# A change to a kernel

A Trainium2 kernel in Tile. Each change is traced through the code before it is run; then its result is given, and at the end why.

## The inputs

From the reference program:

~~~python
D_MODEL = 1024
BATCH = 1
SEQ = 1024
DEPTH = 1
D_MIX = 1024
POOL_WINDOWS = (2, 4, 8, 16)
POOL_WIDTH = 512
POOL_GROUP = POOL_WIDTH // len(POOL_WINDOWS)
N_HEADS = 8
N_KV_HEADS = 2
HEAD_DIM = 64
ATTN_WIDTH = N_HEADS * HEAD_DIM
KV_WIDTH = N_KV_HEADS * HEAD_DIM
N_IDX_HEADS = 8
IDX_DIM = 64
TOPK_MAX = 256
ROPE_THETA = 10000.0
Q_BLOCK = 128
EPS = 1e-6
SPLITS = (POOL_WIDTH, POOL_WIDTH, ATTN_WIDTH, KV_WIDTH, KV_WIDTH, ATTN_WIDTH,
          N_IDX_HEADS * IDX_DIM, IDX_DIM, N_IDX_HEADS)
D_IN_PROJ = 2888
DEPTH_2 = 2
N_MIXERS = 2
EXPAND = 2
D_INNER = EXPAND * D_MODEL
GLA_HEADS = 4
GLA_KEY_DIM = D_MODEL // 2
GLA_DK = GLA_KEY_DIM // GLA_HEADS
GLA_DV = D_INNER // GLA_HEADS
GLA_GATE_RANK = 16
GLA_GATE_TAU = 16.0
GLA_CHUNK = 64
GLA_IN = 2 * GLA_KEY_DIM + 2 * D_INNER + GLA_GATE_RANK
S5_GROUP = 16
S5_GROUPS = D_INNER // S5_GROUP
S5_STATE = 64
S5_DT_MIN = 1e-3
S5_DT_MAX = 1e-1
S5_IN = 2 * D_INNER
N_GLA = (DEPTH_2 + 1) // 2
N_S5 = DEPTH_2 // 2
def setup_inputs(seed=0):
    out = dict(first_inputs(seed))
    for name, value in second_inputs(seed + 1).items():
        if name != "x":
            out[name + "_2"] = value
    return out
def setup_inputs(seed=0):
    import zlib
    import numpy as np
    out = dict(_drawn_inputs(seed))
    spreads = {}
    factors = {'b_ada': 4.151,
     'q_norm_w': 8.0,
     'k_norm_w': 8.0,
     'gla_norm_2': 5.698,
     'gla_head_gain_2': 36.222,
     's5_norm_2': 47.412,
     's5_lam_re_2': 64.0,
     's5_lam_im_2': 23.845,
     's5_log_dt_2': 26.487,
     's5_b_re_2': 42.552,
     's5_b_im_2': 42.296,
     's5_c_re_2': 42.152,
     's5_c_im_2': 42.688,
     's5_b_glu_2': 60.053,
     'final_norm_2': 31.843}
    for name, (base, spread) in spreads.items():
        noise = np.random.default_rng([zlib.crc32(name.encode()), seed]).standard_normal(out[name].shape)
        drawn = base * np.exp(spread * noise) if base else spread * noise
        out[name] = __import__('jax').numpy.asarray(drawn.astype(out[name].dtype))
    for name, factor in factors.items():
        out[name] = (out[name] * factor).astype(out[name].dtype)
    return out
~~~

## The kernel

This version passes the check below. Parts that the changes do not touch are left out, as marked.

~~~python
from collections import deque
from contextlib import ExitStack
import numpy as np
import concourse.bass as bass
import concourse.tile as tile
from concourse import mybir
from concourse.masks import make_identity
F = mybir.dt.float32
R = mybir.dt.float32r
I32 = mybir.dt.int32
I16 = mybir.dt.int16
U16 = mybir.dt.uint16
BF = mybir.dt.bfloat16
AF = mybir.ActivationFunctionType
OP = mybir.AluOpType
# ... lines 16 to 18 left out
S = 1024
D = 1024
P = 128
NST = S // P
# ... lines 23 to 27 left out
def f32(ap):
    return ap.bitcast(F)
def row_bcast(ap, n, parts=P):
    return bass.AP(tensor=ap.tensor, offset=ap.offset, ap=[[0, parts], [1, n]])
class WStream:
    RING = 6
# ... lines 34 to 39 left out
        self.tiles = {}
# ... lines 41 to 45 left out
        self.gate = {}
        self.lo_of = {}
        self.hi_eng = ["act"]
        self.lo_eng = ["pool"]
    def put(self, kk, n, src, gate=None, lo=None):
        i = len(self.pieces)
        self.pieces.append((kk, n, src))
        if lo is not None:
            self.lo_of[i] = lo
        if gate is not None:
            self.gate[i] = gate
        return i
    def add(self, parts, kk, n):
        step = max(1, 1024 // n)
        ids = []
# ... lines 61 to 80 left out
    def pump(self, n=1):
        for _ in range(n):
            self.ahead()
            i = self.n_split
            if i >= self.n_dma or not (i in self.extra or i < self.released + self.RING):
                return
            kk, w, src = self.pieces[i]
            pool = self.extra.get(i, self.pool)
            hi = pool.tile([P, kk, w], R, name="whi")
            lo = pool.tile([P, kk, w], R, name="wlo")
            self.tiles[i] = (hi, lo)
            raw = self.raws.pop(i)
            self.n_split += 1
            if isinstance(src, tuple):
                for t, ap in zip((hi, lo), src):
                    self.g.nc.sync.dma_start(f32(t), ap)
                continue
            self.g.copy(self.hi_eng[i % len(self.hi_eng)], hi, raw)
            self.g.sub(self.lo_of.get(i, self.lo_eng[i % len(self.lo_eng)]), lo, raw, f32(hi))
        self.ahead()
    def take(self, ids):
        while self.n_split <= ids[-1]:
            n = self.n_split
            self.pump(1)
            assert self.n_split > n, "the ring is full"
        return [self.tiles[i] for i in ids]
# ... lines 107 to 109 left out
class G:
    def __init__(self, tc, A, ctx):
# ... lines 112 to 114 left out
        self.cst = ctx.enter_context(tc.tile_pool(name="cst", bufs=1))
        self.ps = ctx.enter_context(tc.tile_pool(name="ps", bufs=4, space=PSUM))
        self.psb = ctx.enter_context(tc.tile_pool(name="psb", bufs=2, space=PSUM))
        self.dram = ctx.enter_context(tc.tile_pool(name="dram", bufs=1, space=DRAM))
        self.ws = WStream(self, ctx)
    def bank(self):
        return self.ps.tile([P, 512], F, name="mm")
    def big(self):
        return self.psb.tile([P, 1024], F, name="big")
    def copy(self, eng, out, in_):
        nc = self.nc
        if eng == "act":
            nc.scalar.copy(out, in_)
        elif eng == "dve":
            nc.vector.tensor_copy(out, in_)
        else:
            nc.gpsimd.tensor_copy(out, in_)
    def tt(self, eng, out, a, b, op):
        e = self.nc.vector if eng == "dve" else self.nc.gpsimd
        e.tensor_tensor(out, a, b, op)
    def sub(self, eng, out, a, b):
        self.tt(eng, out, a, b, OP.subtract)
    def mm3(self, out, lhs, rhs, start, stop):
        nc = self.nc
        nc.tensor.matmul(out, lhsT=lhs[0], rhs=rhs[0], start=start, stop=False)
        nc.tensor.matmul(out, lhsT=lhs[0], rhs=rhs[1], start=False, stop=False)
        nc.tensor.matmul(out, lhsT=lhs[1], rhs=rhs[0], start=False, stop=stop)
    def rsqrt(self, pool, out, ssq, n, scale):
        nc = self.nc
        v = pool.tile([P, n], F, name=f"rs_v{n}", bufs=2 if n == 1 else 1)
        h = pool.tile([P, n], F, name=f"rs_h{n}", bufs=2 if n == 1 else 1)
        t = pool.tile([P, n], F, name=f"rs_t{n}", bufs=2 if n == 1 else 1)
        if n <= 4:
            nc.gpsimd.tensor_scalar(v, ssq, scale, EPS, op0=OP.mult, op1=OP.add)
            nc.gpsimd.tensor_tensor(h, v, self.mhalf[:, :n], OP.pow)
            nc.vector.tensor_tensor(t, h, h, OP.mult)
            nc.vector.tensor_tensor(t, t, v, OP.mult)
            nc.vector.scalar_tensor_tensor(t, t, -3.0, h, op0=OP.add, op1=OP.mult)
            nc.vector.tensor_scalar(out, t, -0.5, None, op0=OP.mult)
            return
        nc.vector.tensor_scalar(v, ssq, scale, EPS, op0=OP.mult, op1=OP.add)
        nc.vector.tensor_scalar(h.bitcast(I32), v.bitcast(I32), 1, None, op0=OP.logical_shift_right)
        nc.vector.tensor_scalar(out.bitcast(I32), h.bitcast(I32), -1.0, float(0x5F3759DF - 0x80000000),
                                op0=OP.mult, op1=OP.add)
        nc.vector.tensor_scalar(h, v, 0.5, None, op0=OP.mult)
        for _ in range(3):
            nc.vector.tensor_tensor(t, out, out, OP.mult)
            nc.vector.tensor_tensor(t, t, h, OP.mult)
            nc.vector.scalar_tensor_tensor(out, t, -1.5, out, op0=OP.add, op1=OP.mult)
# ... lines 164 to 168 left out
def load_vectors(g):
# ... lines 170 to 179 left out
    g.ident = g.cst.tile([P, P], F, name="ident")
# ... lines 181 to 185 left out
    ps = g.bank()
# ... lines 187 to 196 left out
    for half in range(2):
# ... lines 198 to 208 left out
def gemm_nat(g, hT, st, W, n, ps, rel=None):
# ... lines 210 to 219 left out
def gemm_tr(g, hT, half, W, c0, m, ps, rel=None):
# ... lines 221 to 236 left out
def block1(g, ctx_out):
    nc, tc, A, ws = g.nc, g.tc, g.A, g.ws
# ... lines 239 to 242 left out
    def pool(stack, name, bufs=1, side="left"):
        return stack.enter_context(tc.tile_pool(name=name, bufs=bufs, side=side, reuse_waits="tile"))
# ... lines 245 to 258 left out
    hpool = pool(hp, "b1h", side="right")
# ... lines 260 to 263 left out
    with ExitStack() as ph:
# ... lines 265 to 267 left out
        def load_x(i):
            nc.sync.dma_start(xn[:, 2 * i:2 * i + 2, :],
                              x[i * 256:(i + 1) * 256, :].rearrange("(t p) d -> p t d", p=P))
# ... lines 271 to 277 left out
        acc = sp.tile([P, 2 * D], F, name="acc")
# ... lines 279 to 285 left out
        def norm_x(half):
            sl = slice(half * 4, half * 4 + 4)
            for i in range(half * 4, half * 4 + 4):
                jk = sp.tile([P, D], BF, name="jk")
# ... lines 290 to 312 left out
        for half in range(2):
# ... lines 314 to 333 left out
    per = pool(bp, "b1per")
# ... lines 335 to 362 left out
    def norm_scale(pl, src, nh, dst, name):
        sq = pl.tile([P, nh, 64], F, name=name, bufs=1)
        nc.scalar.activation(sq, src, AF.Square)
        ss = pl.tile([P, nh], F, name=f"hss{nh}")
        nc.vector.tensor_reduce(ss, sq, axis=AX.X, op=OP.add)
# ... lines 368 to 382 left out
    W = ws.take(pk)
    for st in range(NST):
        ps = g.bank()
# ... lines 386 to 401 left out
    def key_index():
# ... lines 403 to 407 left out
        for half in range(2):
            hs = slice(half * 4, half * 4 + 4)
# ... lines 410 to 419 left out
    def keys():
        k3 = [kv[:, :, h * 64:h * 64 + 64] for h in range(2)]
        ss = sp.tile([P, 2, NST], F, name="kss", bufs=1)
# ... lines 423 to 453 left out
    def evac_qi(st, ps):
        t2 = sp.tile([P, 8, 64], F, name="qt2", bufs=1)
# ... lines 456 to 462 left out
    def tr_q(hl, dst, engs):
        ps = g.big()
        for i in range(8):
            nc.tensor.transpose(ps[:, i * P:(i + 1) * P].bitcast(R), hl[:, i].rearrange("p a b -> p (a b)"), g.identr)
        pv = ps.rearrange("p (h s) -> p h s", h=8)
# ... lines 468 to 488 left out
    W = ws.take(pqi)
# ... lines 490 to 494 left out
    for n in range(len(order) + 2):
        gs = gemm_steps(W, order[n], 512, ps := g.bank()) if n < len(order) else iter(())
# ... lines 497 to 509 left out
        for _ in gs:
# ... lines 511 to 516 left out
    for _ in kg:
# ... lines 518 to 524 left out
    def topk():
        th = tp.tile([P, 6], F, name="tkth")
        cnt = tp.tile([P, 6], F, name="tkc")
        above = tp.tile([P, 6], F, name="tka")
        inc = tp.tile([P, 6], F, name="tki")
        top = tp.tile([P, 6], F, name="tkh")
        jk = tp.tile([P, S], BF, name="tkg")
# ... lines 532 to 590 left out
        for _ in range(n):
# ... lines 592 to 609 left out
        nc.scalar.activation(m, a, AF.Copy, scale=1.0 / w)
# ... lines 611 to 615 left out
        for half in range(2):
# ... lines 617 to 623 left out
    for gi in (3, 2, 1, 0):
        W = ws.take(pug[gi])
# ... lines 626 to 645 left out
    def evac_q(st, ps):
        src = qpl.tile([P, 8, 64], F, name="qsrc")
        pv = ps.rearrange("p (h j) -> p h j", h=8)
# ... lines 649 to 652 left out
        t2 = qpl.tile([P, 8, 64], F, name="qt2")
# ... lines 654 to 663 left out
    W = ws.take(pq)
    ws.lo_eng = ["dve"]
    pend = deque()
    for st in range(NST):
        ps = g.bank()
# ... lines 669 to 674 left out
    W = ws.take(pga)
    ws.lo_eng = ["pool"]
    for st in range(NST):
        ps = g.bank()
# ... lines 679 to 686 left out
    for _ in tk_gen:
# ... lines 688 to 693 left out
    with ExitStack() as ph:
# ... lines 695 to 704 left out
        for c in range(4):
            cs = slice(c * 256, c * 256 + 256)
# ... lines 707 to 769 left out
        def values(i):
# ... lines 771 to 773 left out
            hs = slice(hp_ * 2, hp_ * 2 + 2)
# ... lines 775 to 789 left out
            def pv(j, pt):
# ... lines 791 to 823 left out
        def out_block(b):
# ... lines 825 to 844 left out
            rst = ap.tile([P, 1], F, name="rst")
# ... lines 846 to 849 left out
        def run(gens):
            gens = [ge for ge in gens if ge is not None]
# ... lines 852 to 868 left out
def pool_of(g, stack, name, bufs=1, side="left"):
    return stack.enter_context(g.tc.tile_pool(name=name, bufs=bufs, side=side, reuse_waits="tile"))
# ... lines 871 to 883 left out
def exp_exact(g, pl, out, x, w):
# ... lines 885 to 896 left out
    for i in range(1, 8):
        f *= i
        coefs.append(1.0 / f)
    horner(nc, out, r, coefs[::-1])
    nc.vector.tensor_scalar(m, n, -126.0, 127.0, op0=OP.max, op1=OP.min)
    nc.vector.tensor_tensor(n, n, m, OP.subtract)
# ... lines 903 to 906 left out
def sincos_exact(g, pl, sn, cs, x, w):
# ... lines 908 to 933 left out
    for out, one, other, step in ((sn, a, b, 0.0), (cs, b, a, 1.0)):
# ... lines 935 to 942 left out
def s5_tables(g):
    g.w_mat = g.dram.tile([P, P, P], F, name="w_mat")
    g.v_mat = g.dram.tile([2, P, P, P], F, name="v_mat")
    g.kp_d = g.dram.tile([P, 16, 240], F, name="kp_d")
    g.scan_d = g.dram.tile([2, P, P], F, name="scan_d")
def s5_prep(g, side):
    nc, A = g.nc, g.A
    NG, GQ, GN = 128, 32, 4
    whole = ExitStack()
    pl = pool_of(g, whole, "prep", side=side)
    part = ExitStack()
    pa = pool_of(g, part, "prepa", side=side)
# ... lines 955 to 980 left out
    cs = pa.tile([P, 64], F, name="cs")
    sincos_exact(g, pa, sn, cs, bb, 64)
# ... lines 983 to 987 left out
    nc.vector.tensor_tensor(Lr[:, 1, :], er, cs, OP.mult)
    nc.vector.tensor_tensor(Li[:, 1, :], er, sn, OP.mult)
    t1 = pa.tile([P, 4, 64], F, name="lt1")
    for m in (1, 2, 4):
# ... lines 992 to 996 left out
        nc.vector.tensor_tensor(t1[:, :m], ai, bi, OP.mult)
        nc.vector.tensor_tensor(outr, outr, t1[:, :m], OP.subtract)
        nc.vector.tensor_tensor(outi, ar, bi, OP.mult)
        nc.vector.tensor_tensor(t1[:, :m], ai, br, OP.mult)
        nc.vector.tensor_tensor(outi, outi, t1[:, :m], OP.add)
# ... lines 1002 to 1005 left out
    t2 = pa.tile([P, 64], F, name="lt2")
    nr = pa.tile([P, 64], F, name="nr")
    nc.vector.tensor_tensor(den, lre, lre, OP.mult)
    nc.vector.tensor_tensor(t2, lim, lim, OP.mult)
    nc.vector.tensor_tensor(den, den, t2, OP.add)
# ... lines 1011 to 1014 left out
    nc.vector.tensor_tensor(t2, Li[:, 1, :], lim, OP.mult)
    nc.vector.tensor_tensor(co[:, 0], co[:, 0], t2, OP.add)
# ... lines 1017 to 1019 left out
    nc.vector.tensor_tensor(t2, nr, lim, OP.mult)
    nc.vector.tensor_tensor(co[:, 3], co[:, 3], t2, OP.subtract)
# ... lines 1022 to 1025 left out
    ps = g.bank()
    for i in range(2):
        nc.tensor.transpose(ps[:, i * P:(i + 1) * P], co[:, 2 * i:2 * i + 2, :].rearrange("p a b -> p (a b)"), g.ident)
    nc.tensor.transpose(ps[0:16, 256:384], dnat, g.ident)
    nc.vector.tensor_copy(ctb, ps[:, 0:256].rearrange("p (a g) -> p a g", a=2))
    nc.vector.tensor_copy(dT, ps[0:16, 256:384])
    for k in range(9):
        ps = g.bank()
        for i, b0 in enumerate((1, 4, 0, 2)):
            nc.tensor.transpose(ps[:, i * P:(i + 1) * P], nat[:, k, b0:b0 + 2, :].rearrange("p a b -> p (a b)"), g.ident)
        nc.scalar.copy(tab[:, :, k, :], ps.rearrange("p (i g) -> p i g", i=4))
        yield
    nc.sync.dma_start(g.scan_d[0], tab[:, 2, 8, :])
    sM = pa.tile([P, P], F, name="sM")
    nc.gpsimd.tensor_scalar(sM, tab[:, 3, 8, :], -1.0, 1.0, op0=OP.mult, op1=OP.mult)
    nc.sync.dma_start(g.scan_d[1], sM)
    part.close()
    pb = pool_of(g, whole, "prepb", side=side)
    def load(q):
        qs = slice(q * GQ, q * GQ + GQ)
        Bst = pb.tile([P, GQ, 16], F, name="Bst")
        Bsw = pb.tile([P, GQ, 16], F, name="Bsw")
# ... lines 1048 to 1051 left out
        for j, nm in enumerate(("s5_c_re_2", "s5_c_im_2")):
            c = pb.tile([P, 4, P], F, name=f"Cn{j}")
# ... lines 1054 to 1056 left out
            Cn.append(c)
        return Bst, Bsw, Cn
    nxt = load(0)
    yield
    for q in range(NG // GQ):
        qs = slice(q * GQ, q * GQ + GQ)
        Bst, Bsw, Cn = nxt
        B1 = pb.tile([P, GQ, 16], F, name="B1")
        B2 = pb.tile([P, GQ, 16], F, name="B2")
# ... lines 1066 to 1071 left out
        for j in range(2):
            ps = g.bank()
            for a in range(4):
                nc.tensor.transpose(ps[:, a * P:(a + 1) * P], Cn[j][:, a, :], g.ident)
            C = pb.tile([P, GQ, 16], F, name=f"C{j}")
            nc.scalar.copy(C.rearrange("p g o -> p (g o)"), ps)
            CC.append(C)
# ... lines 1079 to 1081 left out
        nc.gpsimd.tensor_tensor(B2, B2, Bsw, OP.subtract)
        dd = pb.tile([16, GQ, 16], F, name="dd")
        nc.gpsimd.tensor_tensor(dd, g.ident[0:16, 0:16][:, None, :].to_broadcast([16, GQ, 16]),
                                dT[:, qs, None].to_broadcast([16, GQ, 16]), OP.mult)
        yield
        def first(g0):
            gs = slice(g0, g0 + GN)
            gg = slice(q * GQ + g0, q * GQ + g0 + GN)
            vc = pb.tile([P, GN, 9, 16], F, name="vc", bufs=2)
            vt = pb.tile([P, GN, 9, 16], F, name="vt")
            for out, C, ty in ((vc, CC[0], 0), (vt, CC[1], 1)):
                nc.vector.tensor_tensor(out, C[:, gs, None, :].to_broadcast([P, GN, 9, 16]),
# ... lines 1094 to 1096 left out
            wsb = pb.tile([P, GN, 8, 16], F, name="wsb", bufs=2)
            wt = pb.tile([P, GN, 8, 16], F, name="wt")
            for out, Bm, ty in ((wsb, B1, 2), (wt, B2, 3)):
                tk = tab[:, ty, 0:8, gg][:, ::-1, :]
                nc.gpsimd.tensor_tensor(out, Bm[:, gs, None, :].to_broadcast([P, GN, 8, 16]),
# ... lines 1102 to 1107 left out
        for g0 in range(0, GQ, GN):
            gs = slice(g0, g0 + GN)
            gg = slice(q * GQ + g0, q * GQ + g0 + GN)
            vc, wsb = made
            if g0 + GN < GQ:
                made = first(g0 + GN)
                yield
            vh = pb.tile([P, GN, 8, 16], R, name="vh")
            vl = pb.tile([P, GN, 8, 16], R, name="vl")
            nc.scalar.copy(vh, vc[:, :, 1:9, :])
            nc.gpsimd.tensor_tensor(vl, vc[:, :, 1:9, :], f32(vh), OP.subtract)
            for i, v in enumerate((vh, vl)):
                nc.sync.dma_start(g.v_mat[i, :, gg, :], f32(v).rearrange("p g k o -> p g (k o)"))
            kt = pb.tile([16, GN, P], F, name="ktl")
            ps = g.bank()
            for i in range(GN):
                nc.tensor.matmul(ps[0:16, i * P:(i + 1) * P], lhsT=B1[:, g0 + i, :],
                                 rhs=vc[:, i, 0:8, :].rearrange("p k o -> p (k o)"), start=True, stop=True)
            nc.scalar.copy(kt, ps[0:16].rearrange("p (a b) -> p a b", a=GN))
            nc.vector.tensor_tensor(kt[:, :, 0:16], kt[:, :, 0:16], dd[:, gs, :], OP.add)
            nc.sync.dma_start(g.kp_d[gg, :, 112:240].rearrange("g i x -> i g x"), kt)
            ps = g.bank()
            for i in range(GN):
                nc.tensor.transpose(ps[:, i * P:(i + 1) * P], wsb[:, i].rearrange("p t i -> p (t i)"), g.ident)
            wo = pb.tile([P, GN, P], F, name="wo")
            nc.scalar.copy(wo, ps.rearrange("p (a b) -> p a b", a=GN))
            nc.sync.dma_start(g.w_mat[:, gg, :], wo)
            if g0 == GN and q + 1 < NG // GQ:
                nxt = load(q + 1)
            yield
    whole.close()
    g.prep_steps = None
def gla(g, xn2, xstack, prep):
    nc, tc, A, ws = g.nc, g.tc, g.A, g.ws
# ... lines 1142 to 1147 left out
    pv = [ws.add([wcols(1024 + i * 512, 512)], 8, 512) for i in range(4)]
# ... lines 1149 to 1153 left out
    z_d = g.dram.tile([4, S, 512], F, name="gz_d")
    hp = ExitStack()
    hpool = pool_of(g, hp, "glh")
    hT = (hpool.tile([P, 8, S], R, name="h_hi"), hpool.tile([P, 8, S], R, name="h_lo"))
    build_hT(g, xn2, hT, g.col("gla_norm_2"))
    xstack.close()
    pp = ExitStack()
    zpp = pool_of(g, pp, "glz", bufs=2)
    dp = ExitStack()
    spp = pool_of(g, dp, "glw", bufs=2)
    prep_gen = prep("right")
    def step(n=1):
        for _ in range(n):
            next(prep_gen, None)
# ... lines 1168 to 1172 left out
    W = ws.take(pr)
    for half in range(2):
        ps = g.bank()
        gemm_tr(g, hT, half, W, 0, 16, ps[0:16], pr if half else None)
        nc.scalar.copy(rT[:, half * 512:half * 512 + 512], ps[0:16])
        ws.pump(1)
    rmask = spp.tile([P, S], BF, name="rmask", bufs=1)
    nc.gpsimd.memset(rmask, 1.0)
    nc.gpsimd.memset(rmask.rearrange("p (c t) -> p c t", t=64)[:, :, 0:1], 0.0)
    def decay(h):
        la = spp.tile([P, S], F, name="la", bufs=1)
        for half in range(2):
            sl = slice(half * 512, half * 512 + 512)
            ps = g.bank()
# ... lines 1187 to 1193 left out
            nc.vector.tensor_tensor(la[:, sl], la[:, sl], e, OP.subtract)
        nc.vector.tensor_tensor_scan(la, rmask, la, 0.0, OP.mult, OP.add)
        nc.sync.dma_start(b_d[h], la)
    for i in range(2):
        W = ws.take(pqk[i])
        for h in range(4):
            for half in range(2):
                ps = g.bank()
                gemm_tr(g, hT, half, W, h * P, P, ps, pqk[i] if h == 3 and half else None)
                st_ = zpp.tile([P, 512], F, name="stg", bufs=3)
                g.copy("act" if half else "dve", st_, ps)
                nc.sync.dma_start(q_d[i, h, :, half * 512:half * 512 + 512], st_)
                ws.pump(1)
# ... lines 1207 to 1209 left out
    dp.close()
    cp = ExitStack()
    core_pools = []
    def open_core():
        for _ in prep_gen:
            pass
        core_pools.append(pool_of(g, cp, "gll", bufs=2, side="right"))
        t = load(0, 0)
        yield
        yield from prep_unit(0, 0, t)
    core_gen = iter(())
    def load(h, half):
        t = {}
        sl = slice(half * 512, half * 512 + 512)
# ... lines 1224 to 1227 left out
    def load_vz(h, st):
        sl = slice(st * P, (st + 1) * P)
# ... lines 1230 to 1232 left out
        nc.sync.dma_start(z, z_d[h, sl, :])
        return v, z
    def split_v(v, eng):
        hi = wk2.tile([P, 512], R, name="vh")
        lo = wk2.tile([P, 512], R, name="vl")
        nc.scalar.copy(hi, v)
        g.sub(eng, lo, v, f32(hi))
        return hi, lo
    def prep_unit(h, half, t):
# ... lines 1242 to 1257 left out
        nc.gpsimd.tensor_tensor(c8(ek), c8(bc)[:, :, 63:64].to_broadcast([P, 8, 64]), c8(bc), OP.subtract)
# ... lines 1259 to 1263 left out
        def split(nm, src, eng, bufs=2):
            hi = core_pools[0].tile([P, 512], R, name=nm + "h", bufs=bufs)
            lo = core_pools[0].tile([P, 512], R, name=nm + "l", bufs=bufs)
            nc.scalar.copy(hi, src)
# ... lines 1268 to 1282 left out
        ps = g.bank()
        for p in range(4):
            nc.tensor.transpose(ps[:, p * P:(p + 1) * P], ek[:, p * P:(p + 1) * P], g.ident)
        ke = (core_pools[0].tile([P, 512], R, name="keh"), core_pools[0].tile([P, 512], R, name="kel"))
        nc.scalar.copy(ke[0], ps)
        nc.vector.tensor_tensor(ke[1], ps, f32(ke[0]), OP.subtract)
        u["ke"] = ke
        yield
        ps = g.bank()
        for p in range(4):
            for e, lh in ((0, "kg"), (1, "kk")):
                o = slice(p * P + e * 64, p * P + e * 64 + 64)
                g.mm3(ps[:, o], [a[:, p * P:(p + 1) * P] for a in u[lh]], [a[:, o] for a in u["qg"]], True, True)
        am = core_pools[0].tile([P, 512], F, name="am", bufs=1)
        nc.scalar.copy(am, ps)
# ... lines 1298 to 1304 left out
    def core(h, st, v, z):
        u = res[h, st // 4]
        p = st % 4
        sl = slice(p * P, (p + 1) * P)
        pb = g.big()
        pk, po = pb[:, 0:512], pb[:, 512:1024]
        if st < NST - 1:
            g.mm3(pk, [a[:, sl] for a in u["ke"]], v, True, True)
        g.mm3(po, [a[:, sl] for a in u["am"]], v, True, st == 0)
        yield
        if st > 0:
            g.mm3(po, [a[:, sl] for a in u["qp"]], st8["S"][1:], False, True)
        if st < NST - 1:
# ... lines 1318 to 1324 left out
            nc.scalar.copy(Shi, Sf)
# ... lines 1326 to 1328 left out
        rst = wk2.tile([P, 1], F, name="rst")
        y = wk2.tile([P, 512], F, name="y")
        nc.scalar.activation(y, po, AF.Square, accum_out=ssq)
        g.rsqrt(wk2, rst, ssq, 1, 1.0 / 512)
        nc.vector.scalar_tensor_tensor(y, po, rst, z, op0=OP.mult, op1=OP.mult)
        yield
        ps = g.bank()
        for j in range(4):
            nc.tensor.transpose(ps[:, j * P:(j + 1) * P], y[:, j * P:(j + 1) * P], g.ident)
        yh = wk2.tile([P, 4, P], R, name="yh")
        yl = wk2.tile([P, 4, P], R, name="yl")
        pv_ = ps.rearrange("p (a b) -> p a b", a=4)
        nc.scalar.copy(yh, pv_)
        nc.vector.tensor_tensor(yl, pv_, f32(yh), OP.subtract)
        yield
        if st == 0:
            if h > 0:
                ws.release(pwo[h - 1])
            st8["W"] = ws.take(pwo[h])
        for nh in range(2):
            cs = slice(nh * 512, nh * 512 + 512)
            ps = g.bank()
            for j in range(4):
                g.mm3(ps, (yh[:, j], yl[:, j]), [a[:, 0, cs] for a in st8["W"][j]], j == 0, j == 3)
            nc.vector.tensor_tensor(xacc[:, st, cs], xacc[:, st, cs], ps, OP.add)
        if h == 3:
            nc.sync.dma_start(g.x3_d[st * P:(st + 1) * P, :], xacc[:, st, :])
            ssq = wk2.tile([P, 1], F, name="ssq")
            rst = wk2.tile([P, 1], F, name="rst")
            jk = wk2.tile([P, D], BF, name="y")
            nc.scalar.activation(jk, xacc[:, st, :], AF.Square, accum_out=ssq)
            g.rsqrt(wk2, rst, ssq, 1, 1.0 / D)
            nc.vector.tensor_scalar(xacc[:, st, :], xacc[:, st, :], rst, None, op0=OP.mult)
    for kind, pw, dst in ((0, pv, v_d), (1, pz, z_d)):
        for h in range(4):
            W = ws.take(pw[h])
            if kind == 1 and h == 3:
                core_gen = open_core()
            for st in range(NST):
                ps = g.bank()
                gemm_nat(g, hT, st, W, 512, ps, pw[h] if st == NST - 1 else None)
                st_ = zpp.tile([P, 512], F, name="stg", bufs=3)
                if kind == 0:
                    g.copy("act" if st % 2 else "dve", st_, ps)
                else:
                    nc.scalar.activation(st_, ps, AF.Silu)
                    g.tt("dve", st_, st_, gain, OP.mult)
                nc.sync.dma_start(dst[h, st * P:(st + 1) * P, :], st_)
                ws.pump(1)
                step(1 if (h * NST + st) % 4 else 2)
                next(core_gen, None)
    for _ in core_gen:
        pass
    pp.close()
    hp.close()
    outs = ExitStack()
    xacc = pool_of(g, outs, "xacc").tile([P, NST, D], F, name="xacc")
    nc.sync.dma_start(xacc, g.x2_d.rearrange("(t p) d -> p t d", p=P))
    wp = ExitStack()
    wk2 = pool_of(g, wp, "glk", bufs=2)
# ... lines 1389 to 1394 left out
    nxt = load(*units[1])
    gens = deque()
    def turn():
        first = list(gens)
        if len(first) == 4:
            first.append(first.pop(0))
        for ge in first:
            if next(ge, 0) == 0:
                gens.remove(ge)
    pg = iter(())
    for n, (h, st) in enumerate(items):
        if st % 4 == 0:
            for _ in pg:
                pass
            ui = n // 4 + 1
            pg = prep_unit(*units[ui], nxt) if ui < len(units) else iter(())
            nxt = load(*units[ui + 1]) if ui + 1 < len(units) else None
        gens.append(core(h, st, vs.pop(n), vz.pop(n)[1]))
        if n + 1 < len(items):
            vs[n + 1] = split_v(vz[n + 1][0], "pool" if n % 2 else "dve")
        turn()
        next(pg, None)
        if n + 2 < len(items):
            vz[n + 2] = load_vz(*items[n + 2])
        next(pg, None)
        ws.pump(1)
    while gens:
        turn()
    ws.release(pwo[3])
    wp.close()
    cp.close()
    return xacc, outs
def s5(g, xn3, xstack, out):
    nc, A, ws = g.nc, g.A, g.ws
    w_in = A["s5_w_in_2"][0]
    w_glu = A["s5_w_glu_2"][0]
    w_out = A["s5_w_out_2"][0]
    NO = 16
    LAG = 2
    u_d = g.dram.tile([8, 16, P, P], F, name="su_d")
    z_d = g.dram.tile([NO, P, S], F, name="sz_d")
# ... lines 1436 to 1442 stand in the diff
    hpool = pool_of(g, hp, "s5h", side="right")
    hT = (hpool.tile([P, 8, S], R, name="h_hi"), hpool.tile([P, 8, S], R, name="h_lo"))
    build_hT(g, xn3, hT, g.col("s5_norm_2"), perm=True)
    xstack.close()
    xp = ExitStack()
    X = pool_of(g, xp, "s5x").tile([P, P, P], F, name="X")
    nc.gpsimd.memset(X[:, 0], 0.0)
    def octet(o):
        return slice(o * 8, o * 8 + 8)
    def put_u(o):
        return ws.put(8, P, [((slice(None),) * 3, u_d.rearrange("t i g c -> (t i) g c")[:, octet(o), :])],
                      gate=lambda: spilled[o])
    def put_T(o):
        kp = g.kp_d
        src = []
        for t in range(8):
            src.append(((slice(t * 16, t * 16 + 16), slice(None), slice(None)),
                        bass.AP(tensor=kp.tensor, offset=kp.offset + o * 8 * 3840 + (7 - t) * 16,
                                ap=[[240, 16], [3840, 8], [1, P]])))
# ... lines 1462 to 1467 stand in the diff
    for i in range(NO + LAG):
        first.append(("u" if i < NO else "z", i % NO, put_cols(w_in, 8, i * P)))
# ... lines 1470 to 1486 stand in the diff
        stage = stg.tile([P, S], F, name="w4")
        project(W, stage, ids)
        for j in range(8):
            nc.sync.dma_start(u_d[:, :, o * 8 + j, :].rearrange("t i c -> i t c"),
                              stage[j * 16:j * 16 + 16, :].rearrange("p (t c) -> p t c", t=8))
        spilled[o] = True
# ... lines 1493 to 1499 stand in the diff
        ps = g.big()
        for j in range(8):
            g.mm3(ps[:, j * P:(j + 1) * P], [a[:, j, :] for a in W], [a[:, j, :] for a in U], True, True)
        nc.vector.tensor_copy(X[:, 1:P, octet(o)], ps.rearrange("p (g n) -> p n g", g=8)[:, 0:P - 1, :])
        ps = g.big()
        for j in range(8):
            g.mm3(ps[:, j * P:(j + 1) * P], [a[:, j, :] for a in U], [a[:, j, :] for a in T], True, True)
        ws.release(ids)
        yp = stg.tile([P, 8, 8, 16], F, name="w4")
# ... lines 1509 to 1539 stand in the diff
    y_hi = ypool.tile([P, NO, 512], R, name="y_hi")
    y_lo = ypool.tile([P, NO, 512], R, name="y_lo")
# ... lines 1542 to 1581 stand in the diff
    def load_y(pair):
        sl = slice(pair * 2, pair * 2 + 2)
        t = stg.tile([P, 2, 512], F, name="w4")
        nc.sync.dma_start(t, y_d[sl].rearrange("e p c -> p e c"))
        g.copy("act" if pair % 2 else "dve", y_hi[:, sl], t)
        g.sub("pool" if pair % 2 else "dve", y_lo[:, sl], t, f32(y_hi[:, sl]))
    qp = ExitStack()
    qpool = pool_of(g, qp, "s5q")
    q_hi = qpool.tile([P, NO, 512], R, name="q_hi")
    q_lo = qpool.tile([P, NO, 512], R, name="q_lo")
    fn = qpool.tile([P, D], F, name="fn")
# ... lines 1593 to 1611 stand in the diff
                if k == 8:
                    ws.release(pglu[half][e][:1])
                    ws.pump(1)
# ... lines 1615 to 1634 stand in the diff
                for nh in range(2):
# ... lines 1636 to 1660 stand in the diff
        g = G(tc, A, ctx)
        g.x2_d = g.dram.tile([S, D], F, name="x2_d")
        g.x3_d = g.dram.tile([S, D], F, name="x3_d")
        with tc.manual_schedule():
            load_vectors(g)
            s5_tables(g)
            xs = ExitStack()
            xn2 = block1(g, xs)
            xacc, outs = gla(g, xn2, xs, lambda side: s5_prep(g, side))
            s5(g, xacc, outs, A["out"])
_INS = [
    "x", "c", "norm_w", "w_ada", "b_ada", "w_in", "q_norm_w", "k_norm_w", "w_pool", "pool_scale", "w_out",
    "gla_norm_2", "gla_w_in_2", "gla_w_gate_up_2", "gla_b_gate_2", "gla_head_gain_2", "gla_w_out_2", "s5_norm_2",
    "s5_w_in_2", "s5_lam_re_2", "s5_lam_im_2", "s5_log_dt_2", "s5_b_re_2", "s5_b_im_2", "s5_c_re_2", "s5_c_im_2",
    "s5_d_2", "s5_w_glu_2", "s5_b_glu_2", "s5_w_out_2", "final_norm_2",
]
def _shape_tables():
    half = 32
    freqs = (10000.0 ** (-np.arange(half, dtype=np.float32) / half)).astype(np.float32)
    ang = np.arange(S, dtype=np.float32)[:, None] * freqs[None]
    c = np.cos(ang).astype(np.float32)
    s = np.sin(ang).astype(np.float32)
    t = np.arange(1, 17, dtype=np.float32)
    inv = np.stack([1.0 / np.minimum(t, w) for w in (2, 4, 8, 16)]).astype(np.float32)
    return {"rope_cos": np.concatenate([c, c], 1), "rope_sin": np.concatenate([-s, s], 1), "inv_count": inv}
def kernel(**inputs):
    import concourse.bacc as _bacc
    from concourse.bass_utils import run_bass_kernel_spmd as _run
    nc = _bacc.Bacc("TRN2", target_bir_lowering=False, num_devices=1)
    arrays, A = {}, {}
    given = {name: inputs[name] for name in _INS}
    given.update(_shape_tables())
    for name, value in given.items():
        a = np.ascontiguousarray(value)
        arrays[f"in_{name}_dram"] = a
        A[name] = nc.dram_tensor(f"in_{name}_dram", a.shape, mybir.dt.from_np(a.dtype), kind="ExternalInput").ap()
    A["out"] = nc.dram_tensor("out_0_dram", (1, S, D), F, kind="ExternalOutput").ap()
    with tile.TileContext(nc) as tc:
        model_kernel(tc, A)
    r = _run(nc, [arrays], core_ids=[0])
    return r.results[0]["out_0_dram"]
~~~

## The check

Each version is built for the chip and then run in the instruction-level simulator with its race detector on. The run must end, and the outputs must be finite and agree with the reference within bounds. A version can fail by a data race, a semaphore race, a deadlock, NaN or inf, wrong values, a read of memory that it has not written, or a refusal by the build. The simulator fills memory that was never written with NaN and refuses most reads of bytes that still belong to an earlier tile. Tile gives a tile its slot at its first write; tiles of one tag take their slots in the order in which the code first writes them, while other ready work may be reordered; a deadlock over slots is found when the kernel is built.

## Change 1, to the kernel above

~~~diff
--- before.py
+++ after.py
@@ -1436,7 +1436,7 @@
     yp_d = g.dram.tile([NO, P, S], F, name="syp_d")
     y_d = g.dram.tile([NO, P, 512], F, name="sy_d")
     spilled = [False] * NO
-    scanned = [False]
+    scanned = [False, False]
     sp = ExitStack()
     stg = pool_of(g, sp, "s5s", bufs=3, side="right")
     hp = ExitStack()
@@ -1462,6 +1462,8 @@
         return ws.put(8, P, src)
     def put_m(m, o):
         return ws.put(8, P, [((slice(None),) * 3, m[:, octet(o), :])])
+    def put_V(o):
+        return ws.put(8, P, (g.v_mat[0, :, octet(o), :], g.v_mat[1, :, octet(o), :]))
     def put_cols(w, nk, c0):
         return [ws.put(8, P, [((slice(None),) * 3, g.kview(w, k0 * P, 8, c0, P))]) for k0 in range(0, nk, 8)]
     first = []
@@ -1470,17 +1472,19 @@
         if i >= LAG:
             first.append(("x", i - LAG, [put_u(i - LAG), put_m(g.w_mat, i - LAG), put_T(i - LAG)]))
     second = [(i, put_cols(w_in, 8, 2048 + i * P)) for i in range(LAG, NO)]
-    third = [[ws.put(8, P, X[:, :, octet(o)].rearrange("p n g -> p g n"), gate=lambda: scanned[0]),
-              ws.put(8, P, (g.v_mat[0, :, octet(o), :], g.v_mat[1, :, octet(o), :]))] for o in range(NO)]
+    NA = 5
+    third = [[put_V(o),
+              ws.put(8, P, X[:, :, octet(o)].rearrange("p n g -> p g n"), gate=lambda o=o: scanned[o >= NA])]
+             for o in range(NO)]
     pglu, pout = [], []
     for half in range(2):
         pglu.append([put_cols(w_glu, 16, e * P) for e in range(NO)])
         pout.append([ws.put(1, S, [((slice(None),) * 3, g.kview(w_out, k * P, 1, 0, S))]) for k in range(16)])
-    def project(W, stage, ids):
+    def project(W, stage, ids, silu=False):
         for half in range(2):
             ps = g.bank()
             gemm_tr(g, hT, half, W, 0, P, ps, ids if half else None)
-            g.copy("act", stage[:, half * 512:half * 512 + 512], ps)
+            nc.scalar.activation(stage[:, half * 512:half * 512 + 512], ps, AF.Silu if silu else AF.Copy)
             ws.pump(1)
     def do_u(o, ids):
         W = ws.take(ids)
@@ -1493,7 +1497,7 @@
     def do_z(i, ids):
         W = ws.take(ids)
         stage = stg.tile([P, S], F, name="w4")
-        project(W, stage, ids)
+        project(W, stage, ids, True)
         nc.sync.dma_start(z_d[i], stage)
     def do_x(o, ids):
         U, W, T = ws.take(ids)
@@ -1509,31 +1513,42 @@
         nc.scalar.copy(yp.rearrange("c t g o -> c g t o"), ps.rearrange("c (g t o) -> c g t o", g=8, t=8))
         nc.sync.dma_start(yp_d[o], yp.rearrange("c t g o -> c (t g o)"))
         ws.pump(2)
-    def scan():
-        t1 = hpool.tile([P, P], F, name="sc1")
-        t2 = hpool.tile([P, P], F, name="sc2")
-        LM = hpool.tile([P, 2, P], F, name="scLM")
-        nc.sync.dma_start(LM, g.scan_d.rearrange("a p g -> p a g"))
+    LM = hpool.tile([P, 2, P], F, name="scLM")
+    nc.sync.dma_start(LM, g.scan_d.rearrange("a p g -> p a g"))
+    def scan(g0, g1):
+        gs = slice(g0, g1)
+        t1 = hpool.tile([P, g1 - g0], F, name="sc1")
+        t2 = hpool.tile([P, g1 - g0], F, name="sc2")
         for n in range(2, P):
-            nc.vector.tensor_tensor(t2[0:64], X[64:128, n - 1], LM[64:128, 1], OP.mult)
-            nc.vector.tensor_tensor(t2[64:128], X[0:64, n - 1], LM[0:64, 1], OP.mult)
-            nc.vector.tensor_tensor(t1, X[:, n - 1], LM[:, 0], OP.mult)
-            nc.vector.tensor_tensor(t2, t2, X[:, n], OP.add)
-            nc.vector.tensor_tensor(X[:, n], t1, t2, OP.add)
+            nc.vector.tensor_tensor(t2[0:64], X[64:128, n - 1, gs], LM[64:128, 1, gs], OP.mult)
+            nc.vector.tensor_tensor(t2[64:128], X[0:64, n - 1, gs], LM[0:64, 1, gs], OP.mult)
+            nc.vector.tensor_tensor(t1, X[:, n - 1, gs], LM[:, 0, gs], OP.mult)
+            nc.vector.tensor_tensor(t2, t2, X[:, n, gs], OP.add)
+            nc.vector.tensor_tensor(X[:, n, gs], t1, t2, OP.add)
             yield
     ws.hi_eng, ws.lo_eng = ["act"], ["pool", "dve", "dve"]
+    sgen = scan(0, NA * 8)
     for kind, i, ids in first:
         {"u": do_u, "x": do_x, "z": do_z}[kind](i, ids)
-    sgen = scan()
-    per = -(-(P - 2) // len(second))
+        if kind == "x" and i >= NA:
+            for _ in range(-(-(P - 2) // (NO - NA))):
+                next(sgen, None)
+    for _ in sgen:
+        pass
+    scanned[0] = True
+    sgen = scan(NA * 8, P)
+    per = -(-(P - 2) // (len(second) - 1))
     ws.hi_eng, ws.lo_eng = ["act"], ["pool"]
+    early = []
     for i, ids in second:
+        if i == NO - 1:
+            for o in range(2):
+                early.append(stg.tile([P, 8, P], F, name="w4"))
+                nc.sync.dma_start(early[o], yp_d[o].rearrange("c (t x) -> c t x", t=8))
         do_z(i, ids)
         for _ in range(per):
             next(sgen, None)
-    for _ in sgen:
-        pass
-    scanned[0] = True
+    scanned[1] = True
     hp.close()
     yp = ExitStack()
     ypool = pool_of(g, yp, "s5y", side="right")
@@ -1542,40 +1557,48 @@
     wpool = pool_of(g, xp, "s5w", bufs=2)
     ypend = deque()
     def load_yp(o):
-        t = stg.tile([P, 8, P], F, name="w4")
-        nc.sync.dma_start(t, yp_d[o].rearrange("c (t x) -> c t x", t=8))
-        return t
+        for t, y in enumerate((y_hi, y_lo)):
+            nc.sync.dma_start(f32(y[:, o]), yp_d[o, :, t * 512:t * 512 + 512])
     def y_out():
         o, ya = ypend.popleft()
-        for half in range(2):
+        pb = g.big()
+        for t in range(8):
+            nc.tensor.transpose(pb[:, t * P:(t + 1) * P], ya[:, t], g.ident)
+        nc.scalar.copy(y_hi[:, o], pb[:, 0:512])
+        nc.vector.tensor_tensor(y_lo[:, o], pb[:, 0:512], f32(y_hi[:, o]), OP.subtract)
+        stage = wpool.tile([P, 512], F, name="w2")
+        nc.vector.tensor_copy(stage, pb[:, 512:1024])
+        nc.sync.dma_start(y_d[o], stage)
+    AHEAD = 3
+    ws.hi_eng, ws.lo_eng = ["act"], ["pool"]
+    for o in range(2, AHEAD):
+        load_yp(o)
+    ws.pump(ws.RING)
+    for o in range(NO):
+        V, X_ = ws.take(third[o])
+        ya = early[o] if o < 2 else stg.tile([P, 8, P], F, name="w4")
+        for a in range(2):
             ps = g.bank()
-            for t in range(4):
-                nc.tensor.transpose(ps[:, t * P:(t + 1) * P], ya[:, half * 4 + t], g.ident)
-            if half == 0:
-                nc.scalar.copy(y_hi[:, o], ps)
-                nc.vector.tensor_tensor(y_lo[:, o], ps, f32(y_hi[:, o]), OP.subtract)
-            else:
-                stage = wpool.tile([P, 512], F, name="w2")
-                nc.vector.tensor_copy(stage, ps)
-                nc.sync.dma_start(y_d[o], stage)
-    ws.hi_eng, ws.lo_eng = ["act"], ["pool"]
-    nxt = load_yp(0)
-    for o in range(NO):
-        X_, V = ws.take(third[o])
-        ps = g.big()
-        for j in range(8):
-            g.mm3(ps[:, j * P:(j + 1) * P], [a[:, j, :] for a in X_], [a[:, j, :] for a in V], True, True)
+            for j in range(4):
+                g.mm3(ps[:, j * P:(j + 1) * P], [b[:, a * 4 + j, :] for b in X_], [b[:, a * 4 + j, :] for b in V],
+                      True, True)
+            yh = ya[:, :, a * 64:a * 64 + 64]
+            y4 = yh.rearrange("c t (g o) -> c t g o", g=4)
+            pv = ps.rearrange("c (g t o) -> c t g o", g=4, t=8)
+            for b, y in enumerate((y_hi, y_lo)):
+                ts = slice(b * 4, b * 4 + 4)
+                part = y4[:, ts]
+                if o >= 2:
+                    part = f32(y[:, o]).rearrange("c (t g o) -> c t g o", t=4, g=8)[:, :, a * 4:a * 4 + 4]
+                nc.vector.tensor_tensor(y4[:, ts], part, pv[:, ts], OP.add)
+            nc.scalar.activation(yh, yh, AF.Gelu_apprx_tanh)
         ws.release(third[o])
-        ya = nxt
-        if o + 1 < NO:
-            nxt = load_yp(o + 1)
-        y4 = ya.rearrange("c t (g o) -> c t g o", g=8)
-        nc.vector.tensor_tensor(y4, y4, ps.rearrange("c (g t o) -> c t g o", g=8, t=8), OP.add)
-        nc.scalar.activation(ya, ya, AF.Gelu_apprx_tanh)
         if ypend:
             y_out()
         ypend.append((o, ya))
-        ws.pump(2)
+        ws.pump(3)
+        if o + AHEAD < NO:
+            load_yp(o + AHEAD)
     y_out()
     xp.close()
     ws.hi_eng, ws.lo_eng = ["act"], ["pool", "dve"]
@@ -1593,19 +1616,55 @@
     nc.sync.dma_start(fn, row_bcast(A["final_norm_2"], D))
     x3v = g.x3_d.rearrange("(c t) d -> t c d", t=8)
     outv = out[0].rearrange("(c t) d -> t c d", t=8)
+    def load_z(half, e):
+        t = stg.tile([P, 2, 512], F, name="w4")
+        nc.sync.dma_start(t[:, 1], z_d[e, :, half * 512:half * 512 + 512])
+        return t
+    def gate(e, t):
+        nc.vector.tensor_tensor(t[:, 0], f32(y_hi[:, e]), f32(y_lo[:, e]), OP.add)
+        g.tt("dve" if e % 2 else "pool", t[:, 0], t[:, 0], t[:, 1], OP.mult)
+    def finish(row, a, jk):
+        ss = qpool.tile([P, 3], F, name="fss", bufs=2)
+        rst = qpool.tile([P, 1], F, name="frs", bufs=2)
+        for nh in range(2):
+            nc.scalar.activation(jk, a[:, nh * 512:nh * 512 + 512], AF.Square, accum_out=ss[:, nh:nh + 1])
+        yield
+        nc.vector.tensor_tensor(ss[:, 2:3], ss[:, 0:1], ss[:, 1:2], OP.add)
+        g.rsqrt(qpool, rst, ss[:, 2:3], 1, 1.0 / D)
+        nc.vector.scalar_tensor_tensor(a, a, rst, fn, op0=OP.mult, op1=OP.mult)
+        nc.sync.dma_start(outv[row], a)
+    def accumulators():
+        acc = []
+        for tq in range(4):
+            if tq < 2:
+                a = g.big()
+                acc.append([a[:, 0:512], a[:, 512:]])
+            else:
+                acc.append([g.bank(), g.bank()])
+        return acc
+    def load_x(row):
+        x4 = stg.tile([P, D], F, name="w4")
+        nc.sync.dma_start(x4, x3v[row])
+        return x4
+    def add_x(x4, a):
+        for nh in range(2):
+            cs = slice(nh * 512, nh * 512 + 512)
+            nc.vector.tensor_tensor(x4[:, cs], x4[:, cs], a[nh], OP.add)
+    def late(tiles, acc):
+        for tq in (2, 3, 0, 1):
+            if tq < 2:
+                tiles[tq] = load_x(tq)
+                yield
+                add_x(tiles[tq], acc[tq])
+            yield from finish(tq, tiles[tq], g.bank())
+            yield
+    fp = ExitStack()
+    rest = iter(())
+    zs = deque([load_z(0, 0)])
     for half in range(2):
         hs = slice(half * 512, half * 512 + 512)
-        def gate(e):
-            t = stg.tile([P, 2, 512], F, name="w4")
-            nc.sync.dma_start(t[:, 1], z_d[e, :, hs])
-            nc.vector.tensor_tensor(t[:, 0], f32(y_hi[:, e]), f32(y_lo[:, e]), OP.add)
-            g.tt("pool", t[:, 0], t[:, 0], t[:, 1], OP.mult)
-            nc.scalar.activation(t[:, 1], t[:, 1], AF.Sigmoid)
-            g.tt("dve", t[:, 0], t[:, 0], t[:, 1], OP.mult)
-            return t
-        nxt = gate(0)
+        gate(0, zs[0])
         for e in range(NO):
-            t = nxt
             W = ws.take(pglu[half][e][:1])
             ps = g.bank()
             for k in range(16):
@@ -1615,20 +1674,22 @@
                     W = ws.take(pglu[half][e][1:])
                 g.mm3(ps, [a[:, k % 8, :] for a in W[0]], (y_hi[:, k], y_lo[:, k]), k == 0, k == 15)
             ws.release(pglu[half][e][1:])
+            ws.pump(2)
+            t = zs.popleft()
+            for _ in range(2):
+                next(rest, None)
             if e + 1 < NO:
-                nxt = gate(e + 1)
+                zs.append(load_z(half, e + 1))
+                gate(e + 1, zs[0])
             nc.scalar.activation(t[:, 1], ps, AF.Sigmoid, bias=g.col("s5_b_glu_2")[:, e:e + 1])
             g.tt("dve", t[:, 0], t[:, 0], t[:, 1], OP.mult)
             nc.scalar.copy(q_hi[:, e], t[:, 0])
             g.sub("dve", q_lo[:, e], t[:, 0], f32(q_hi[:, e]))
-            ws.pump(1)
-        acc = []
-        for tq in range(4):
-            if tq < 2:
-                a = g.big()
-                acc.append([a[:, 0:512], a[:, 512:]])
-            else:
-                acc.append([g.bank(), g.bank()])
+        acc = accumulators()
+        if half == 1:
+            yp.close()
+            x4 = pool_of(g, fp, "s5f", side="right").tile([P, 5, D], F, name="x4")
+            nc.sync.dma_start(x4[:, 0:4], x3v[4:8].rearrange("t c d -> c t d"))
         for k in range(16):
             W = ws.take(pout[half][k:k + 1])[0]
             for tq in range(4):
@@ -1636,25 +1697,30 @@
                     g.mm3(acc[tq][nh], [a[:, k, tq * P:(tq + 1) * P] for a in (q_hi, q_lo)],
                           [a[:, 0, nh * 512:nh * 512 + 512] for a in W], k == 0, k == 15)
             ws.release(pout[half][k:k + 1])
-            ws.pump(1)
+            ws.pump(2)
             if half == 0 and k < 8:
                 load_y(k)
-        for tq in range(4):
-            x4 = stg.tile([P, D], F, name="w4")
-            nc.sync.dma_start(x4, x3v[half * 4 + tq])
-            ss = qpool.tile([P, 2], F, name="fss")
-            for nh in range(2):
-                cs = slice(nh * 512, nh * 512 + 512)
-                nc.vector.tensor_tensor(x4[:, cs], x4[:, cs], acc[tq][nh], OP.add)
-                nc.scalar.activation(acc[tq][nh], x4[:, cs], AF.Square, accum_out=ss[:, nh:nh + 1])
-            s1 = qpool.tile([P, 1], F, name="fs1")
-            rst = qpool.tile([P, 1], F, name="frs")
-            nc.vector.tensor_tensor(s1, ss[:, 0:1], ss[:, 1:2], OP.add)
-            g.rsqrt(qpool, rst, s1, 1, 1.0 / D)
-            nc.vector.scalar_tensor_tensor(x4, x4, rst, fn, op0=OP.mult, op1=OP.mult)
-            nc.sync.dma_start(outv[half * 4 + tq], x4)
+            if half == 0 and k == 12:
+                tiles = {tq: load_x(tq) for tq in (2, 3)}
+        if half == 0:
+            zs.append(load_z(1, 0))
+            for tq in (2, 3):
+                add_x(tiles[tq], acc[tq])
+            rest = late(tiles, acc)
+            next(rest)
+        else:
+            gens = []
+            for tq in range(4):
+                for nh in range(2):
+                    cs = slice(nh * 512, nh * 512 + 512)
+                    nc.vector.tensor_tensor(x4[:, tq, cs], x4[:, tq, cs], acc[tq][nh], OP.add)
+                gens.append(finish(4 + tq, x4[:, tq], x4[:, 4, 0:512]))
+                next(gens[-1])
+                if tq:
+                    next(gens[tq - 1], None)
+            next(gens[-1], None)
+    fp.close()
     qp.close()
-    yp.close()
     sp.close()
 def model_kernel(tc, A):
     with ExitStack() as ctx:
~~~

### Trace

1. Hunks in order.
 - `scanned` gets two flags.
 - `put_V` is added. `third` becomes `[V, X]`, with gate `scanned[o >= NA]`, NA = 5.
 - `project` uses `activation` with Silu or Copy; `do_z` stores silu(z).
 - `LM` is loaded early; `scan(g0, g1)` runs on columns 0:40 and then 40:128, tags `sc1`/`sc2`.
 - The scans are interleaved with `first` and `second`; two `early` tiles come from `stg` (tag `w4`, 3 slots).
 - `load_yp` writes into `y_hi`/`y_lo`. The `third` loop uses two `mm` banks per octet, and `y_out` uses a `big`.
 - `load_z`, `gate`, `finish`, `accumulators`, `late` and pool `s5f` are added; `yp.close()` moves up.

2. Does the first scan read X before it is filled? `do_x(o)` writes `X[:, 1:P, octet(o)]`. The scan starts after x 5, when octets 0 to 4 (columns 0:40) are written, and X[:, 0] is memset. Trips i = 5..15 are 11, each ceil(126/11) = 12 steps, so 132 against 126 needed; n = 2..127 all run, and `for _ in sgen: pass` drains any rest. Later `do_x` calls write columns 40 and up, outside the scanned range.

3. Second scan: `second` has i = 2..15, 14 entries, and per = ceil(126/13) = 10. After 13 entries 130 calls have been made, so n = 127 has run before the last one. The removed drain loop is therefore not needed before `scanned[1] = True`. A body precedes each yield, so call 126 completes n = 127.

4. Scan operands: `X[64:128, n-1, gs]` and `LM[64:128, 1, gs]` start at partition 64, and the next pair at 0, so the two SBUF inputs share a quadrant. `sc1` is 160 bytes, then 352, in one slot; the second tile's first write follows the first generator's last use. This takes less than the earlier 512.

5. Can an X piece be split too soon? X pieces for o < 5 need `scanned[0]`, set before `second`; all their columns are final then. Pieces for o = 5..15 need `scanned[1]`, set before the third loop. The lambda binds `o=o`. `ids` are V then X, ascending, and `V, X_ = ws.take(third[o])` matches. The body of `ahead` is left out; the gate's use there is taken from its name and from the earlier version. With 6 ring slots, three octets fit, and `put_V`'s DMA goes only into a slot under `self.released + self.RING`.

6. `early`: at i = 15 two `w4` tiles are written by DMA from `yp_d[0]` and `yp_d[1]`, which `do_x` wrote long before. The stage of `do_z(15)` takes the third slot. In the third loop o = 2 writes a new `w4` tile, in the stage's slot once `z_d[15]` has been stored. o = 3 needs a slot back: `y_out` for octet 0 ran in trip o = 1. Trip 15 needs tile 12's slot, read last in trip 13. No shortage.

7. Which `y_hi` bytes are read as the partial output? `load_yp(2)` runs before the loop, and trip o loads o+3 while o + 3 < 16, giving 3..15. With 2 that covers every o >= 2. `y_hi[:, o]` holds t = 0..3 and `y_lo[:, o]` t = 4..7 of the row `(t x)`; `part` views them as `[P,4,4,16]`, equal to `y4[:, ts]` and `pv[:, ts]`. The real `y_hi[:, o]` is written by `y_out` in trip o+1, after those reads. The tile `ya` is not preloaded for o >= 2, but both ts halves are written for each a before Gelu reads `yh`. Only one tensor input is in PSUM.

8. PSUM here: `ps` has 4 banks and `psb` 2 × 2, eight in all. Each half writes four 128-column groups into one bank, each started and finished in turn. The transposes in `pb` fill t = 0..3 in its first bank, as `y_hi` expects, and t = 4..7 in the second, for `y_d`. Is the order V, X a trap for the product? lhsT comes from `X_` and rhs from `V`, as before.

9. float32r: `y_hi` is DMA-filled through `f32`, then overwritten by `nc.scalar.copy(y_hi[:, o], ...)` and a subtract into `y_lo` before any matmul takes it. The final writers round to R.

10. Gating arithmetic: before, (y_hi+y_lo)·z·sigmoid(z)·sigmoid(glu). Now the z loaded is silu(z), and `gate` multiplies once. The values agree. `t[:, 1]` is then reused by the GLU sigmoid after `gate` has read it. `load_z(1, 0)` reads columns 512:1024, and `gate(0, zs[0])` in half 1 comes after all eight `load_y` calls.

11. Does `late` run out of `w4` slots? After half 0: tiles 2 and 3 (k = 12) and z(1,0), three held. The first `next(rest)` squares row 2.
 - e = 0: calls 2 and 3 finish row 2 and square row 3, then z(1,1) takes row 2's slot.
 - e = 1: call 4 finishes row 3; call 5 loads x 0; z2 is loaded. Held: z1, x0, z2.
 - e = 2: calls 6 and 7 add and finish row 0; z3 is loaded.
 - e = 3: x1 is loaded and squared; z4 is loaded. Held: z3, x1, z4.
 - e = 4: call 10 finishes row 1.
 All are done well before e = 15.

12. PSUM under `late`: acc 2 and 3 hold all four `mm` banks. Both `add_x` calls read them before `finish(2, ..., g.bank())` takes a fifth tile, so its slot is free. Acc 0 and 1 sit in the bigs until calls 6 and 9; GLU uses only `g.bank()`. The half 1 `accumulators()` bigs are first written after that. No wait closes on a later instruction.

13. `finish`: `ss` [P,3] with two slots. In half 1, `next(gens[-1])` for tq makes its `ss` while tq−1 is live and tq−2 is finished, so two suffice. The last generator gets its second step from `next(gens[-1], None)`. Columns 0 and 1 are written before column 2 is formed. `rsqrt` on GpSimd touches SBUF only.

14. Moved close: `yp.close()` comes after the last GLU trip of half 1, and out-projection reads only `q_hi`/`q_lo`. `x4` is 20 KiB inside the freed 64 KiB, with `reuse_waits="tile"`. Rows 4..7 are loaded as c t d; slot 4 is only an activation scratch, written and never read. `fp`, `qp`, `sp` close in stack order. The `qpool` growth is tens of bytes, and the full total cannot be formed from the printed lines.

15. Forecast: no fault stands. The riskiest access is the partial output staged in `y_hi`/`y_lo`, closed by `ypend` delaying `y_out` one trip past the `part` reads. The slot chain in `late` is closed by row 2's output DMA before `load_z(1, 1)`. What remains is the unseen `ahead` and the SBUF total. The version should pass.

Verdict before the run: it passes the check (chance of passing: 85 in 100).

### Result

The version passed the check.

## Why change 1 passed

A near version deadlocked:

~~~text
DeadlockException: Deadlock detected!
Tile w4_20911 (needed by I-20913, InstTensorTensor from kernel.py::1624) is waiting for a slot of tag 'w4' (without tag= or offset=, a tile's tag is its name) of pool 's5s' (bufs=3); all of that tag's slots are held by w4_20744, w4_20746, w4_20838.
If the tiles on a line above must be live at the same time, raise bufs= for their tag or give some of them another tag.
  line 1761, in kernel: with tile.TileContext(nc) as tc:
~~~

From that version to this one:

~~~diff
--- before.py
+++ after.py
@@ -1625,9 +1625,11 @@
         g.tt("dve" if e % 2 else "pool", t[:, 0], t[:, 0], t[:, 1], OP.mult)
     def finish(row, a, jk):
-        ss = qpool.tile([P, 1], F, name="fss", bufs=2)
+        ss = qpool.tile([P, 3], F, name="fss", bufs=2)
         rst = qpool.tile([P, 1], F, name="frs", bufs=2)
-        nc.scalar.activation(jk, a, AF.Square, accum_out=ss)
+        for nh in range(2):
+            nc.scalar.activation(jk, a[:, nh * 512:nh * 512 + 512], AF.Square, accum_out=ss[:, nh:nh + 1])
         yield
-        g.rsqrt(qpool, rst, ss, 1, 1.0 / D)
+        nc.vector.tensor_tensor(ss[:, 2:3], ss[:, 0:1], ss[:, 1:2], OP.add)
+        g.rsqrt(qpool, rst, ss[:, 2:3], 1, 1.0 / D)
         nc.vector.scalar_tensor_tensor(a, a, rst, fn, op0=OP.mult, op1=OP.mult)
         nc.sync.dma_start(outv[row], a)
@@ -1655,5 +1657,5 @@
                 yield
                 add_x(tiles[tq], acc[tq])
-            yield from finish(tq, tiles[tq], g.bank().bitcast(BF))
+            yield from finish(tq, tiles[tq], g.bank())
             yield
     fp = ExitStack()
@@ -1675,4 +1677,6 @@
             ws.pump(2)
             t = zs.popleft()
+            for _ in range(2):
+                next(rest, None)
             if e + 1 < NO:
                 zs.append(load_z(half, e + 1))
@@ -1682,5 +1686,4 @@
             nc.scalar.copy(q_hi[:, e], t[:, 0])
             g.sub("dve", q_lo[:, e], t[:, 0], f32(q_hi[:, e]))
-            next(rest, None)
         acc = accumulators()
         if half == 1:
@@ -1712,5 +1715,5 @@
                     cs = slice(nh * 512, nh * 512 + 512)
                     nc.vector.tensor_tensor(x4[:, tq, cs], x4[:, tq, cs], acc[tq][nh], OP.add)
-                gens.append(finish(4 + tq, x4[:, tq], x4[:, 4]))
+                gens.append(finish(4 + tq, x4[:, tq], x4[:, 4, 0:512]))
                 next(gens[-1])
                 if tq:
~~~

The tightest place is tag `w4` of pool `s5s`, `bufs=3`, at the start of half 1. Rows 2 and 3 (`tiles = {tq: load_x(tq) for tq in (2, 3)}`) and `load_z(1, 0)` hold all three slots, and `load_z(half, e + 1)` needs a fourth tile at e = 0.

The passing code puts `for _ in range(2): next(rest, None)` before that load. The first of these calls issues the rest of row 2's `finish`, down to `nc.sync.dma_start(outv[row], a)`. Every access that frees row 2's slot therefore precedes the new tile.

The near version called `next(rest, None)` once, after the load, `gate(e + 1, zs[0])` and the GLU tail. The message names a TensorTensor at the first line of `gate` waiting for `w4_20911`, with three tiles holding the slots; likely these are rows 2 and 3 and z(1,0). Row 2's remaining Vector instructions, and z(1,0)'s last reads in the GLU product and the `q_lo` subtract, come later in Vector's order, so nothing could free a slot. The rule comes from the message and the code: under `tc.manual_schedule()`, a slot is freed only by accesses that do not stand behind its waiter. The deadlock is found at build, so nothing reached a chip.

The trace in hindsight. The forecast was right. Step 11 decided it: three tiles held, calls 2 and 3 ahead of z(1,1), row 2's slot reused. Recounted, its later trips hold too: z1, x0, z2 at e = 1 and z3, x1, z4 at e = 3, with call 10 finishing row 1. Step 5 rested on the left-out body of `ahead`, and step 14 left the SBUF total unformed; the pass settles both for the build and the simulator only.

To carry over. When a generator's steps are interleaved with a loop that allocates from the same small tag under `tc.manual_schedule()`, count the live tiles at each allocation and check that the instructions freeing a slot are issued before the new tile's first write, not later on the same engine.
